# A change to a kernel

A Trainium2 kernel in Tile. Each change is traced through the code before it is run; then its result is given, and at the end why.

## The inputs

From the reference program:

~~~python
D_MODEL = 1024
BATCH = 1
SEQ = 256
DEPTH = 2
HEAD_DIM = 64
BLOCK = 128
A_Q_HEADS = 8
A_KV_HEADS = 2
A_WINDOW = 128
B_Q_HEADS = 8
B_KV_HEADS = 2
CMP_LEN = 32
CMP_STRIDE = 16
CMP_HIDDEN = 128
SLC_LEN = 64
N_SLC = 16
N_LOCAL_SLC = 2
B_WINDOW = 512
D_FF = 2816
CONV_WIDTH = 3
ROPE_THETA = 10000.0
EPS = 1e-6
TINY = 1e-30
A_WIDTH = A_Q_HEADS * HEAD_DIM
A_KV_WIDTH = A_KV_HEADS * HEAD_DIM
B_WIDTH = B_Q_HEADS * HEAD_DIM
B_KV_WIDTH = B_KV_HEADS * HEAD_DIM
N_NSA_GATES = 3 * B_Q_HEADS
IN_SIZES = (A_WIDTH, A_KV_WIDTH, A_KV_WIDTH,
            B_WIDTH, B_KV_WIDTH, B_KV_WIDTH, B_KV_WIDTH, B_KV_WIDTH, B_KV_WIDTH, B_KV_WIDTH,
            N_NSA_GATES, D_MODEL, D_MODEL)
IN_COLS = sum(IN_SIZES)
kernel_name = 'hybrid_swa_sink_nsa_convffn'
_drawn_inputs = setup_inputs
def setup_inputs(seed: int = 0) -> dict:
    key = jax.random.key(seed)
    ks = jax.random.split(key, 20)
    f32 = jnp.float32
    def nrm(k, shape, scale):
        return scale * jax.random.normal(k, shape, f32)
    x = nrm(ks[0], (BATCH, SEQ, D_MODEL), 1.0)
    positions = jnp.broadcast_to(jnp.arange(SEQ, dtype=jnp.int32)[None, :], (BATCH, SEQ))
    return {
        'x': x,
        'positions': positions,
        'attn_pre_gain': 1.0 + nrm(ks[1], (DEPTH, D_MODEL), 0.05),
        'attn_post_gain': 1.0 + nrm(ks[2], (DEPTH, D_MODEL), 0.05),
        'ffn_pre_gain': 1.0 + nrm(ks[3], (DEPTH, D_MODEL), 0.05),
        'ffn_post_gain': 1.0 + nrm(ks[4], (DEPTH, D_MODEL), 0.05),
        'w_in': nrm(ks[5], (DEPTH, D_MODEL, IN_COLS), D_MODEL ** -0.5),
        'attn_sinks': nrm(ks[6], (DEPTH, A_Q_HEADS), 1.0),
        'cmp_pos_emb': nrm(ks[7], (DEPTH, 2, CMP_LEN, HEAD_DIM), 0.1),
        'cmp_w1': nrm(ks[8], (DEPTH, 2, CMP_LEN * HEAD_DIM, CMP_HIDDEN), (CMP_LEN * HEAD_DIM) ** -0.5),
        'cmp_b1': nrm(ks[9], (DEPTH, 2, CMP_HIDDEN), 0.01),
        'cmp_w2': nrm(ks[10], (DEPTH, 2, CMP_HIDDEN, HEAD_DIM), CMP_HIDDEN ** -0.5),
        'w_branch_a': nrm(ks[11], (DEPTH, A_WIDTH, D_MODEL), A_WIDTH ** -0.5),
        'w_branch_b': nrm(ks[12], (DEPTH, B_WIDTH, D_MODEL), B_WIDTH ** -0.5),
        'w_out': nrm(ks[13], (DEPTH, D_MODEL, D_MODEL), D_MODEL ** -0.5),
        'ffn_w_up': nrm(ks[14], (DEPTH, D_MODEL, 2 * D_FF), D_MODEL ** -0.5),
        'ffn_conv_w': nrm(ks[15], (DEPTH, CONV_WIDTH, 2 * D_FF), CONV_WIDTH ** -0.5),
        'ffn_conv_b': nrm(ks[16], (DEPTH, 2 * D_FF), 0.01),
        'ffn_w_down': nrm(ks[17], (DEPTH, D_FF, D_MODEL), D_FF ** -0.5),
    }
def setup_inputs(seed=0):
    import zlib
    import numpy as np
    out = dict(_drawn_inputs(seed))
    spreads = {}
    factors = {'cmp_b1': 5.087, 'ffn_conv_b': 4.811}
    for name, (base, spread) in spreads.items():
        noise = np.random.default_rng([zlib.crc32(name.encode()), seed]).standard_normal(out[name].shape)
        drawn = base * np.exp(spread * noise) if base else spread * noise
        out[name] = __import__('jax').numpy.asarray(drawn.astype(out[name].dtype))
    for name, factor in factors.items():
        out[name] = (out[name] * factor).astype(out[name].dtype)
    return out
~~~

## The kernel

This version passes the check below. Parts that the changes do not touch are left out, as marked.

~~~python
import heapq
import math
from contextlib import ExitStack
import concourse.bass as bass
import concourse.tile as tile
from concourse import mybir
from concourse._compat import with_exitstack
F32 = mybir.dt.float32
F32R = mybir.dt.float32r
I32 = mybir.dt.int32
AF = mybir.ActivationFunctionType
ALU = mybir.AluOpType
AX = mybir.AxisListType
P = 128
T = 256
D = 1024
KD = D // P
DEPTH = 2
DFF = 2816
NJ = DFF // P
EPS = 1e-6
TINY = 1e-30
BIG = 3.0e38
GUARD = 1.0e30
MAGIC = 12582912.0
QKV = 2048
SCALE = 64 ** -0.5
C_ID = 0
C_CAUSAL = 128
C_BAND = 384
C_CMP = 640
C_BD = 672
C_FREQ = 680
C_W = 712
R_GAIN, R_B1, R_POS = 0, 32, 36
R_CW, R_CB = 128, 392
R_N = 480
def r32(ap):
    return ap.bitcast(F32)
MANUAL = None
@with_exitstack
def tile_hybrid_trunk(
    ctx: ExitStack,
    tc: tile.TileContext,
    x, positions, attn_pre_gain, attn_post_gain, ffn_pre_gain, ffn_post_gain,
    w_in, attn_sinks, cmp_pos_emb, cmp_w1, cmp_b1, cmp_w2,
    w_branch_a, w_branch_b, w_out, ffn_w_up, ffn_conv_w, ffn_conv_b, ffn_w_down,
    consts, out,
):
    nc = tc.nc
    act, dve, pool, pe = nc.scalar, nc.vector, nc.gpsimd, nc.tensor
    cp = ctx.enter_context(tc.tile_pool(name="cp", bufs=1))
    wp = ctx.enter_context(tc.tile_pool(name="wp", bufs=4))
    ap_ = ctx.enter_context(tc.tile_pool(name="ap", bufs=1))
    sp = ctx.enter_context(tc.tile_pool(name="sp", bufs=4))
    ps = ctx.enter_context(tc.tile_pool(name="ps", bufs=2, space=bass.MemoryType.PSUM))
    if MANUAL:
        ctx.enter_context(tc.manual_schedule(engines=MANUAL))
    uid = [0]
    def nm(s):
        uid[0] += 1
        return f"{s}_{uid[0]}"
    def bank(tag):
        return ps.tile([P, 512], F32, tag=tag, name=nm(tag))
    def k4(dt=F32):
        return sp.tile([P, D], dt, tag="k4", bufs=3, name=nm("k4"))
    def k2(dt=F32):
        return sp.tile([P, 512], dt, tag="k2", bufs=9, name=nm("k2"))
    def k1(dt=F32):
        return sp.tile([P, T], dt, tag="k1", bufs=11, name=nm("k1"))
    def small(tag, w, bufs=4, dt=F32):
        return sp.tile([P, w], dt, tag=tag, bufs=bufs, name=nm(tag))
    def big8(tag, bufs):
        return ap_.tile([P, KD, T], F32R, tag=tag, bufs=bufs, name=nm(tag))
    def copy(dst, src, scale=1.0):
        act.activation(dst, src, AF.Copy, scale=scale)
    def sub(dst, a, b, eng=None):
        (eng or dve).tensor_tensor(dst, a, b, ALU.subtract)
    clock = [0]
    due = []
    def at(tick, fn):
        heapq.heappush(due, (tick, uid[0], fn))
        uid[0] += 1
    def later(n, fn):
        at(clock[0] + n, fn)
    def run_due():
        while due and due[0][0] <= clock[0]:
            heapq.heappop(due)[2]()
    def part(fn):
        fn()
        clock[0] += 1
        run_due()
    def idle(n):
        for _ in range(n):
            clock[0] += 1
            run_due()
    class Stream:
        def __init__(self):
            self.specs, self.made, self.used = [], [], 0
        def add(self, src, a, b, tag="w", eng=None, ahead=2):
            self.specs.append((src, a, b, tag, eng, ahead))
        def make(self):
# ... lines 103 to 108 left out
            st = wp.tile([P, a, b], F32, tag="st", bufs=4, name=nm("st"))
# ... lines 110 to 115 left out
            if tag == "w":
                hi = wp.tile([P, a, b], F32R, tag="wh", name=nm("wh"))
                lo = wp.tile([P, a, b], F32R, tag="wl", name=nm("wl"))
            elif tag in ("q8", "kB"):
                both = ap_.tile([P, 2, a, b], F32R, tag=tag, bufs=TAGS[tag], name=nm(tag))
                hi, lo = both[:, 0], both[:, 1]
            elif tag == "joint":
                both = wp.tile([P, a, 2, b], F32R, tag="wh", name=nm("wj"))
                hi, lo = both[:, :, 0], both[:, :, 1]
            else:
                hi = ap_.tile([P, a, b], F32R, tag=tag, bufs=TAGS[tag], name=nm(tag))
                lo = ap_.tile([P, a, b], F32R, tag=tag, bufs=TAGS[tag], name=nm(tag))
            copy(hi, st)
            sub(lo, st, r32(hi), eng)
            self.made.append((hi, lo, both))
        def next(self, a, b):
            while len(self.made) < len(self.specs) and len(self.made) <= self.used + self.specs[len(self.made)][5]:
                self.make()
            assert self.specs[self.used][1:3] == (a, b), (self.used, self.specs[self.used][1:3], (a, b))
            self.used += 1
            return self.made[self.used - 1]
    TAGS = {"kB": 1, "sg": 2, "q8": 3}
    W = Stream()
    IN_TILES = [(0, 512), (512, 512), (1536, 512), (2048, 280), (1024, 512), (2328, 384), (2712, 384), (3096, 512), (3608, 512)]
    def stream_layer(l):
        wi = w_in[l].rearrange("(k p) n -> p k n", p=P)
        n = 0
        for i, (c0, w) in enumerate(IN_TILES):
            for c in range(4):
                W.add(wi[:, 2 * c:2 * c + 2, c0:c0 + w], 2, w, eng=pool if (n % 4 == 3 and i > 1) else None,
                      ahead=0 if i == 1 and c < 2 else 2)
                n += 1
            if i == 5:
                for kd in range(2):
                    w1 = cmp_w1[l, kd].rearrange("(pr p) h -> p pr h", p=P)
                    for h in range(4):
                        W.add(w1[:, 4 * h:4 * h + 4, :], 4, P, "joint")
        for wb in (w_branch_a, w_branch_b):
            v = wb[l].rearrange("(k p) n -> p k n", p=P)
# ... lines 155 to 158 left out
        for k in range(8):
            W.add(wo[:, k:k + 1, :], 1, D, {2: "kB", 5: "sg"}.get(k, "w"), ahead=1 if k > 5 else 2)
        wu = ffn_w_up[l].rearrange("(k p) n -> p k n", p=P)
        wd = ffn_w_down[l].rearrange("(j p) n -> p j n", p=P)
        w0 = wu.rearrange("p k (h n) -> p k h n", h=2)[:, :, :, 0:256]
        for c in range(4):
            W.add(w0[:, 2 * c:2 * c + 2], 2, (2, 256), "q8" if c == 0 else "w", ahead=0)
        for j in range(2, NJ + LAG):
            if j < NJ:
                W.add(wu[:, :, j * P:(j + 1) * P], 8, P, ahead=0 if j < 3 else 2)
                W.add(wu[:, :, DFF + j * P:DFF + (j + 1) * P], 8, P, ahead=0 if j < 3 else 2)
            if j >= LAG:
                jj = j - LAG
                W.add(wd[:, jj:jj + 1, :], 1, D, "sg" if jj == NJ - 1 else "kB" if jj == NJ - 2 else "w")
    LAG = 2
    for l in range(DEPTH):
        stream_layer(l)
    X = cp.tile([P, 2, D], F32, name="X")
    xv = x[0].rearrange("(t p) d -> p t d", p=P)
    def gain_tile(which, l):
        g = ap_.tile([P, D], F32, tag="gain", bufs=2, name=nm("gain"))
        nc.sync.dma_start(g, which[l].partition_broadcast(P))
        return g
    cst = cp.tile([P, C_W], F32, name="cst")
# ... lines 183 to 186 left out
    def row_load(start, src):
        n = src.shape[0]
        i = 0
        while i < n:
            r = start + i
            c = min(n - i, P - r % P)
            act.dma_start(rows[r % P:r % P + c, r // P, :], src[i:i + c])
            i += c
    row_load(R_GAIN, attn_pre_gain.rearrange("l (k p) -> (l k) p", p=P))
    act.dma_start(cst[:, P:], consts[:, P:])
    pos_i = cp.tile([P, 2], I32, name="pos_i")
    act.dma_start(pos_i, positions[0].rearrange("(t p) -> p t", p=P), allow_slow_non_contiguous=True)
    sink = cp.tile([P, DEPTH, 8], F32, name="sink")
# ... lines 200 to 203 left out
    ident_r = cp.tile([P, P], F32R, name="ident_r")
# ... lines 205 to 210 left out
    nsink = cp.tile([P, DEPTH, 8], F32, name="nsink")
    neg_half = cp.tile([P, 1], F32, name="neg_half")
    pool.memset(neg_half, -0.5)
    vec = cp.tile([P, R_N], F32, name="vec")
    nc.sync.dma_start(X[:, 1, :], xv[:, 1, :])
    def load_vec(i0, i1):
        b = bank("T")
        w = min(R_N, i1 * P) - i0 * P
        for i in range(i0, i1):
            n = min(P, R_N - i * P)
            pe.transpose(b[:, (i - i0) * P:(i - i0) * P + n], rows[:n, i, :], ident[:n, :n])
        dve.tensor_copy(vec[:, i0 * P:i0 * P + w], b[:, :w])
    def cw(l, c, jj):
        o = R_CW + (l * 3 + c) * 44 + jj
        return vec[:, o:o + 1]
    def cb(l, jj):
        o = R_CB + l * 44 + jj
        return vec[:, o:o + 1]
    VT = [cp.tile([P, 17 * 64], F32R, name=f"VT{i}") for i in range(3)]
    for v in VT:
        pool.memset(r32(v), 0.0)
    tab = cp.tile([P, 4, 2, 64], F32, name="tab")
# ... lines 233 to 256 left out
    def rstd_of(s2):
        r = small("rstd", 1, 8)
        dve.tensor_scalar(r, s2[:, 0:1], s2[:, 1:2], EPS, ALU.add, ALU.add)
        pool.tensor_tensor(r, r, neg_half, ALU.pow)
        return r
    def mean_sq(halves):
        s2 = small("s2", 2, 6)
        j = k4()
        for n, h in enumerate(halves):
            act.activation(j[:, n * 512:(n + 1) * 512], h, AF.Square, scale=1.0 / 32.0, accum_out=s2[:, n:n + 1])
        return s2
    def halves(ap):
        return [ap[:, 0:512], ap[:, 512:1024]]
    def mm3(o, xh, xl, wh, wl, first, last):
        pe.matmul(o, xh, wh, start=first, stop=False, skip_group_check=True)
        pe.matmul(o, xh, wl, start=False, stop=False, skip_group_check=True)
        pe.matmul(o, xl, wh, start=False, stop=last, skip_group_check=True)
    def t4(src, dst_hi, dst_lo):
        b = bank("T")
        for k in range(4):
            pe.transpose(b[:, k * P:(k + 1) * P], src[:, k * P:(k + 1) * P], ident)
        bv = b.rearrange("p (k c) -> p k c", k=4)
        copy(dst_hi, bv)
        sub(dst_lo, bv, r32(dst_hi))
    def t8(src, pair, t):
        tk = slice(t * P, (t + 1) * P)
        for h in range(2):
            t4(src[:, h * 512:(h + 1) * 512], pair[0][:, h * 4:h * 4 + 4, tk], pair[1][:, h * 4:h * 4 + 4, tk])
    def post_norm(t, banks, gain):
        s2 = mean_sq(banks)
        g = [k2(), k2()]
        for n in range(2):
            dve.tensor_tensor(g[n], banks[n], gain[:, n * 512:(n + 1) * 512], ALU.mult)
        r = rstd_of(s2)
        for n in range(2):
            xs = X[:, t, n * 512:(n + 1) * 512]
            dve.scalar_tensor_tensor(xs, g[n], r, xs, ALU.mult, ALU.add)
    def pre_attn(t, pair, gain, rs, delay):
        xg = k4()
        for n in range(2):
            c = slice(n * 512, (n + 1) * 512)
            dve.tensor_tensor(xg[:, c], X[:, t, c], gain[:, c], ALU.mult)
        rs[t] = rstd_of(mean_sq(halves(X[:, t, :])))
        later(delay, lambda: t8(xg, pair, t))
    def pre_attn_first(t, pair, rs):
        tk = slice(t * P, (t + 1) * P)
        for h in range(2):
# ... lines 304 to 312 left out
        rs[t] = rstd_of(mean_sq(halves(X[:, t, :])))
    def attn_layer(l, xp, rs, gains, first):
        xh, xl = xp
        base = clock[0]
        SG = [ap_.tile([P, QKV], F32, tag="sg", bufs=2, name=nm("SG")) for _ in range(2)]
        done = set()
        def in_tile(i, tag, fin, tmajor=False):
# ... lines 320 to 322 left out
            def go(t, c):
                if c not in chs:
                    chs[c] = W.next(2, w)
                ch = chs[c]
                tk = slice(t * P, (t + 1) * P)
                for k in range(2):
                    kk = 2 * c + k
                    mm3(bk[t][:, :w], xh[:, kk, tk], xl[:, kk, tk], ch[0][:, k, :], ch[1][:, k, :], kk == 0, kk == 7)
                if c == 3:
                    fin(t, bk[t])
                if tmajor and t == 1 and c < 2:
                    W.make()
            order = [(t, c) for t in range(2) for c in range(4)] if tmajor else [(t, c) for c in range(4) for t in range(2)]
            for t, c in order:
                part(lambda: go(t, c))
        rq = [None, None]
        last_exp = [None]
        def heads(b, c0, n):
            return b[:, c0:c0 + n * 64].rearrange("p (h d) -> p h d", h=n)
        def rope(src, t, q, h):
            cs, sn = (tab[:, 0, t], tab[:, 1, t]) if q else (tab[:, 2, t], tab[:, 3, t])
            d = k2()[:, 0:h * 64].rearrange("p (h d) -> p h d", h=h)
            e = k2()[:, 0:h * 64].rearrange("p (h d) -> p h d", h=h)
            dve.scalar_tensor_tensor(d, src, rs[t], cs[:, None, :].to_broadcast([P, h, 64]), ALU.mult, ALU.mult)
            for a, b in ((0, 32), (32, 0)):
                dve.scalar_tensor_tensor(e[:, :, a:a + 32], src[:, :, b:b + 32], rs[t],
                                         sn[:, None, a:a + 32].to_broadcast([P, h, 32]), ALU.mult, ALU.mult)
            pool.tensor_tensor(d, d, e, ALU.add)
            return d
        def stack_T(stk, dst, key, n):
            def fn():
                b = bank("T")
                for h in range(4):
                    pe.transpose(b[:, h * P:(h + 1) * P].bitcast(F32R), stk[:, h * P:(h + 1) * P], ident_r)
                copy(dst, b.rearrange("p (h c) -> p h c", h=4) if n == 0 else b.rearrange("p (g s c) -> p g s c", g=2, s=2))
                done.add(key)
            return fn
        def q_rot(qT, t, h0, src, key, delay):
            d = rope(src, t, True, 4)
            stk = k2(F32R)
            sv = stk.rearrange("p (h a d) -> p h a d", h=4, a=2)
            copy(sv[:, :, 0, :], d)
            sub(sv[:, :, 1, :], d, r32(sv[:, :, 0, :]), pool)
            later(delay, stack_T(stk, qT[:, h0:h0 + 4, t * P:(t + 1) * P], key, 0))
        def q_raw(qT, t, h0, src, key, delay):
            if rq[t] is None:
                rq[t] = small("rq", 1)
                pool.tensor_scalar(rq[t], rs[t], -SCALE, None, ALU.mult)
            stk = k2(F32R)
            sv = stk.rearrange("p (h a d) -> p h a d", h=4, a=2)
            copy(sv[:, :, 0, :], src, scale=rq[t])
            dve.scalar_tensor_tensor(sv[:, :, 1, :], src, rq[t], r32(sv[:, :, 0, :]), ALU.mult, ALU.subtract)
            later(delay, stack_T(stk, qT[:, h0:h0 + 4, t * P:(t + 1) * P], key, 0))
        def k_rot(kT, t, src, key, delay):
            rk = rope(src, t, False, 2)
            stk = k2(F32R)
            sv = stk.rearrange("p (g s a d) -> p g s a d", g=2, s=2, a=2)
            kb = rk[:, :, None, :].to_broadcast([P, 2, 2, 64])
            copy(sv[:, :, 0], kb)
            sub(sv[:, :, 1], kb, r32(sv[:, :, 0]))
            later(delay, stack_T(stk, kT[:, :, :, t * P:(t + 1) * P], key, 1))
        def v_split(V, t, src, key):
            vb = V.rearrange("p (b d) -> p b d", d=64)
            vh, vl = vb[:, t * 8 + 1:t * 8 + 6:4, :], vb[:, t * 8 + 3:t * 8 + 8:4, :]
            copy(vh, src, scale=rs[t])
            dve.scalar_tensor_tensor(vl, src, rs[t], r32(vh), ALU.mult, ALU.subtract)
            done.add(key)
        qA, qB, qR = big8("q8", 3), big8("q8", 3), big8("q8", 3)
        kA = ap_.tile([P, 2, 2, T], F32R, tag="kA", name=nm("kA"))
        kB = ap_.tile([P, 2, 2, 2, T], F32R, tag="kB", name=nm("kB"))
        kS, kW = kB[:, 0], kB[:, 1]
        vA, vS, vW = VT
        OB = [[None, None], [None, None]]
        OT = [None, None]
        GE = [None, None]
        NS = [small("ns", 24, 2) for _ in range(2)]
        kvd = [[None, None], [None, None]]
        cc = {}
        def fin_a(t, b):
            q_rot(qA, t, 0, heads(b, 0, 4), ("qA", t, 0), 3)
            q_rot(qA, t, 4, heads(b, 256, 4), ("qA", t, 1), 4)
        def fin_b(t, b):
            k_rot(kA, t, heads(b, 0, 2), ("kA", t), 2)
            v_split(vA, t, heads(b, 128, 2), ("vA", t))
            q_rot(qB, t, 0, heads(b, 256, 4), ("qB", t, 0), 4)
            q_raw(qR, t, 0, heads(b, 256, 4), ("qR", t, 0), 5)
        def fin_c(t, b):
            q_rot(qB, t, 4, heads(b, 0, 4), ("qB", t, 1), 3)
            q_raw(qR, t, 4, heads(b, 0, 4), ("qR", t, 1), 4)
            for kd in range(2):
                kvd[t][kd] = k2()
                dv = kvd[t][kd][:, 0:256].rearrange("p (g a d) -> p g a d", g=2, a=2)
                src = heads(b, 256 + kd * 128, 2)
                copy(dv, src[:, :, None, :].to_broadcast([P, 2, 2, 64]), scale=rs[t])
            if t == 1:
                later(2, lambda: cmp_blocks(0))
                later(3, lambda: cmp_blocks(1))
        def fin_d(t, b):
            k_rot(kS, t, heads(b, 0, 2), ("kS", t), 2)
            v_split(vS, t, heads(b, 128, 2), ("vS", t))
            k_rot(kW, t, heads(b, 256, 2), ("kW", t), 3)
            v_split(vW, t, heads(b, 384, 2), ("vW", t))
        def fin_gate(i):
            c0, w = IN_TILES[i]
            def fin(t, b):
                if i == 3:
                    copy(NS[t], b[:, 0:24], scale=rs[t])
                    copy(SG[t][:, 0:256], b[:, 24:280], scale=rs[t])
                    ge = sp.tile([P, 8, 3], F32, tag="ge", bufs=2, name=nm("ge"))
                    act.activation(ge, NS[t].rearrange("p (h b) -> p h b", b=3), AF.Exp, scale=-1.0)
                    dve.tensor_scalar(ge, ge, 1.0, None, ALU.add)
                    GE[t] = ge
                else:
                    o = c0 - 2072
                    copy(SG[t][:, o:o + w], b[:, :w], scale=rs[t])
            return fin
        class Unit:
            def __init__(self, t, g, br, qT, qn, sets, mask):
                self.t, self.g, self.br, self.qT, self.qn, self.sets, self.mask = t, g, br, qT, qn, sets, mask
                self.ns, self.nk = len(sets), (t + 1) * P
            def scores(self):
                t, g, ns, nk = self.t, self.g, self.ns, self.nk
                assert (self.qn, t, g) in done
                assert all((n, i) in done for _, _, n, _ in self.sets for i in range(t + 1))
# ... lines 447 to 474 left out
            def probs_T(self):
# ... lines 476 to 491 left out
                for s in range(ns):
                    for kb in range(t + 1):
# ... lines 494 to 497 left out
                        copy(ph, b)
                        sub(pl, b, r32(ph))
                        self.ph.append((s, kb, ph, pl))
            def values(self):
# ... lines 502 to 506 left out
                for s, kb, ph, pl in self.ph:
                    V = self.sets[s][1]
                    for par in range(2):
                        c = slice(par * 256, par * 256 + 256)
                        v = []
                        for part_ in range(2):
                            blk = 1 + 2 * ((kb * 2 + g) * 2 + part_) - par
                            v.append(V[:, blk * 64:blk * 64 + P])
                        mm3_(ov, v, ph[:, c], pl[:, c], first)
                        first = False
                done.add(("O", self.br, t, g, self.sets[0][3]))
            def plan(self, tick):
                at(tick, self.scores)
                a = tick + self.d[0]
                at(a, self.probs_T)
                at(a + self.d[1], self.values)
                return a + self.d[1]
            d = (3, 2)
        def mm3_(o, w, ph, pl, first):
            pe.matmul(o, w[0], ph, start=first, stop=False, skip_group_check=True)
            pe.matmul(o, w[1], ph, start=False, stop=False, skip_group_check=True)
            pe.matmul(o, w[0], pl, start=False, stop=True, skip_group_check=True)
        def out_T(br, g):
            if OT[br] is None:
                OT[br] = big8("q8", 3)
            bv = OB[br][g].rearrange("p (k c) -> p k c", k=2)
            ho = OT[br][:, g * 2:g * 2 + 2, :]
            copy(ho, bv)
            sub(OT[br][:, 4 + g * 2:6 + g * 2, :], bv, r32(ho))
        def cmp_blocks(kd):
            M = ap_.tile([P, 8, 18, 5], F32R, tag="M", bufs=2, name=nm("M"))
            cc["M", kd] = M
            pool.memset(r32(M), 0.0)
            b = bank("T")
            for g in range(2):
                for t in range(2):
                    pe.transpose(b[:, (g * 2 + t) * P:(g * 2 + t + 1) * P], kvd[t][kd][:, g * P:(g + 1) * P], ident)
            bv = b.rearrange("p (g c pr two) -> p two pr g c", g=2, c=16, two=2)
            for par in range(2):
                rr = slice(par * 64, par * 64 + 64)
                for g in range(2):
                    ho = M[rr, :, 0:16, g]
                    copy(ho, bv[rr, par, :, g, :])
                    sub(M[rr, :, 0:16, 3 + g], bv[rr, par, :, g, :], r32(ho))
            o = R_POS + (l * 2 + kd) * 16
            pv = vec[:, o:o + 16].rearrange("p (h q) -> p q h", h=2)
            copy(M[:, :, 0:2, 2], pv)
            sub(M[:, :, 2:4, 2], pv, r32(M[:, :, 0:2, 2]))
        def cmp_w2_load(kd):
            w2 = small("w2", 64, 2)
            nc.sync.dma_start(w2, cmp_w2[l, kd])
            w2d = k1(F32R).rearrange("p (s a d) -> p s a d", s=2, a=2)
            w2b = w2[:, None, :].to_broadcast([P, 2, 64])
            copy(w2d[:, 0], w2b)
            sub(w2d[:, 1], w2b, r32(w2d[:, 0]))
            cc["w2", kd] = w2d
        def cmp_hidden(kd):
            M = cc["M", kd]
            hb = bank("S")
            for c in range(4):
                both = W.next(4, P)[2]
                for i in range(4):
                    pr = 4 * c + i
                    o = pr // 8
                    pe.matmul(hb[0:80, 0:256], M[:, pr % 8].rearrange("p c k -> p (c k)")[:, o * 5:o * 5 + 80], both[:, i].rearrange("p s h -> p (s h)"),
                              start=(pr == 0), stop=(pr == 15), skip_group_check=True)
            hv = k1()
            copy(hv[0:80, :], hb[0:80, 0:256])
            cc["hv", kd] = hv
            later(1, lambda: cmp_hidden_T(kd))
        def cmp_hidden_T(kd):
            hv = cc["hv", kd]
            tb = bank("T")
            for i in range(2):
                pe.transpose(tb[:, i * 80:(i + 1) * 80], hv[0:80, i * P:(i + 1) * P], ident[0:80, 0:80])
            hs = small("hs", 160, 2)
            dve.tensor_copy(hs, tb[:, 0:160])
            bs = small("bs", 1, 2)
            b1 = vec[:, R_B1 + l * 2 + kd:R_B1 + l * 2 + kd + 1]
            pool.tensor_tensor(bs, hs[:, 2:3], hs[:, 12:13], ALU.add)
            pool.tensor_tensor(bs, bs, hs[:, 82:83], ALU.add)
            pool.tensor_tensor(bs, bs, b1, ALU.add)
            z, z3 = small("z", 32, 2), small("z3", 32, 2)
            hg = hs.rearrange("p (s c k) -> p s k c", s=2, k=5)
            zg = z.rearrange("p (g c) -> p g c", g=2)
            pool.tensor_scalar(zg, hg[:, 0, 3:5, :], bs, None, ALU.add)
            pool.tensor_tensor(zg, zg, hg[:, 0, 0:2, :], ALU.add)
            pool.tensor_tensor(zg, zg, hg[:, 1, 0:2, :], ALU.add)
            pool.tensor_tensor(z3, z, z, ALU.mult)
            pool.tensor_scalar(z3, z3, 0.044715, 1.0, ALU.mult, ALU.add)
            pool.tensor_tensor(z3, z3, z, ALU.mult)
            cc["z", kd] = (z, z3)
            later(3, lambda: cmp_gelu(kd))
        def cmp_gelu(kd):
            z, z3 = cc["z", kd]
            act.activation(z3, z3, AF.Tanh, scale=math.sqrt(2.0 / math.pi))
            dve.scalar_tensor_tensor(z3, z3, 1.0, z, ALU.add, ALU.mult)
            w2d = cc["w2", kd]
            if kd == 0:
                hh = k1(F32R)[:, 0:64].rearrange("p (s c) -> p s c", s=2)
                copy(hh[:, 0], z3, scale=0.5)
                dve.scalar_tensor_tensor(hh[:, 1], z3, 0.5, r32(hh[:, 0]), ALU.mult, ALU.subtract)
            else:
                zv = z3.rearrange("p (g c) -> p g c", g=2)
                hh = k1(F32R).rearrange("p (s g r c) -> p s g r c", s=2, g=2, r=4)
                for g in range(2):
                    zb = zv[:, g, None, :].to_broadcast([P, 4, 16])
                    copy(hh[:, 0, g], zb, scale=0.5)
                    dve.scalar_tensor_tensor(hh[:, 1, g], zb, 0.5, r32(hh[:, 0, g]), ALU.mult, ALU.subtract)
            def proj():
                o = bank("S")
                if kd == 0:
                    pe.matmul(o[:, 0:64], w2d[:, 0].rearrange("p a d -> p (a d)"), hh.rearrange("p a c -> p (a c)"), start=True, stop=False, skip_group_check=True)
                    pe.matmul(o[:, 0:32], w2d[:, 1].rearrange("p a d -> p (a d)"), hh[:, 0], start=False, stop=True, skip_group_check=True)
                    kc = small("kc", 64, 1)
                    dve.tensor_copy(kc, o[:, 0:64])
                    dve.tensor_tensor(kc[:, 0:32], kc[:, 0:32], kc[:, 32:64], ALU.add)
                    kcs = ap_.tile([P, 2, 2, 16], F32R, tag="kcs", name=nm("kcs"))
                    kcv = kc[:, 0:32].rearrange("p (g c) -> p g c", g=2)
                    copy(kcs[:, :, 0, :], kcv)
                    sub(kcs[:, :, 1, :], kcv, r32(kcs[:, :, 0, :]))
                    cc["k"] = kcs
                    return
                lh = hh[:, 0].rearrange("p g r c -> p (g r c)")
                ll = hh[:, 1].rearrange("p g r c -> p (g r c)")
                mm3(o[:, 0:64], lh, ll, w2d[:, 0, 0, :], w2d[:, 1, 0, :], True, True)
                vr = small("vr", 64, 1)
                vq = small("vq", 64, 1, F32R)
                copy(vq, o[:, 0:64])
                sub(vr, o[:, 0:64], r32(vq))
                vbd = ap_.tile([P, 2, 8, 64], F32R, tag="vbd", name=nm("vbd"))
                bdb = m_bd[:, :, None].to_broadcast([P, 8, 64])
                pool.tensor_tensor(vbd[:, 0], r32(vq)[:, None, :].to_broadcast([P, 8, 64]), bdb, ALU.mult)
                pool.tensor_tensor(vbd[:, 1], vr[:, None, :].to_broadcast([P, 8, 64]), bdb, ALU.mult)
                cc["v"] = vbd
            later(2, proj)
        def cmp_scores(t):
            kcs = cc["k"]
            assert all(("qR", t, i) in done for i in range(2))
            b = bank("S")
            for h in range(8):
                pe.matmul(b[:, h * 32:h * 32 + 32], qR[:, h, t * P:(t + 1) * P], kcs[:, h // 4].rearrange("p s c -> p (s c)"),
                          start=(h == 0), stop=True, skip_group_check=True)
            sm = k1()[:, 0:P].rearrange("p (h c) -> p h c", h=8)
            cc["sm", t] = sm
            mk = m_cmp[:, t * 16:t * 16 + 16]
            bv = b[:, 0:256].rearrange("p (h s c) -> p h s c", h=8, s=2)
            dve.tensor_tensor(sm, bv[:, :, 0, :], mk[:, None, :].to_broadcast([P, 8, 16]), ALU.add)
            dve.tensor_tensor(sm, sm, bv[:, :, 1, :], ALU.add)
            mn, dn = small("cmn", 8, 2), small("cdn", 8, 2)
            dve.tensor_reduce(mn, sm, AX.X, ALU.min)
            dve.tensor_scalar(mn, mn, GUARD, None, ALU.min)
            dve.tensor_tensor(sm, mn[:, :, None].to_broadcast([P, 8, 16]), sm, ALU.subtract)
            last_exp[0] = act.activation(sm, sm, AF.Exp)
            dve.tensor_reduce(dn, sm, AX.X, ALU.add)
            dve.tensor_scalar(dn, dn, TINY, None, ALU.max)
            dve.tensor_tensor(dn, dn, GE[t][:, :, 0], ALU.mult)
            dve.reciprocal(dn, dn)
            dve.tensor_tensor(sm, sm, dn[:, :, None].to_broadcast([P, 8, 16]), ALU.mult)
        def cmp_probs_T():
            b = bank("T")
            for t in range(2):
                pe.transpose(b[:, t * P:(t + 1) * P], cc["sm", t].rearrange("p h c -> p (h c)"), ident)
            ph, pl = k1(F32R), k1(F32R)
            copy(ph, b[:, 0:256])
            sub(pl, b[:, 0:256], r32(ph))
            cc["p"] = ph, pl
        def cmp_values():
            ph, pl = cc["p"]
            vbd = cc["v"]
            for k in range(4):
                o = OB[1][k // 2][:, (k % 2) * 256:(k % 2) * 256 + 256]
                w = [vbd[:, s, 2 * k:2 * k + 2, :].rearrange("p h d -> p (h d)") for s in range(2)]
                mm3_(o, w, ph, pl, False)
        B = lambda k: base + k
        sA, sS, sW = (kA, vA, "kA", 0), (kS, vS, "kS", 1), (kW, vW, "kW", 2)
        for (t, g), tick in zip(((0, 0), (0, 1), (1, 0), (1, 1)), PLAN["A"]):
            e = Unit(t, g, 0, qA, "qA", [sA], m_band).plan(B(tick))
            if t == 1:
                at(max(e, B(PLAN["A"][3])) + 1, lambda g=g: out_T(0, g))
        for g in range(2):
            Unit(0, g, 1, qB, "qB", [sS, sW], m_causal).plan(B(PLAN["B0"][g]))
        for i, (s_, g) in enumerate(((sS, 0), (sS, 1), (sW, 0), (sW, 1))):
            e = Unit(1, g, 1, qB, "qB", [s_], m_causal).plan(B(PLAN["B1"][i]))
        c = B(PLAN["C"])
        at(c, lambda: cmp_scores(0))
        at(c + 1, lambda: cmp_scores(1))
        at(c + 4, cmp_probs_T)
        at(c + 6, cmp_values)
        for g in range(2):
            at(max(c + 6, e) + 1, lambda g=g: out_T(1, g))
        def sigmoids(n):
            with tc.issue_after(last_exp[0].ins):
                for t in range(2):
                    s = SG[t][:, n * D:(n + 1) * D]
                    act.activation(s, s, AF.Sigmoid)
        at(B(max(PLAN["C"] + 1, PLAN["B1"][3])) + 1, lambda: sigmoids(0))
        at(B(74), lambda: sigmoids(1))
        in_tile(0, "mm", fin_a, tmajor=True)
        if first:
# ... lines 707 to 713 left out
        in_tile(5, "mm", fin_gate(5))
        for kd in range(2):
            part(lambda: cmp_hidden(kd))
        for i in range(6, 9):
            in_tile(i, "mm", fin_gate(i))
        gains["attn_post"] = gain_tile(attn_post_gain, l)
        yp = big8("x8", 2), big8("x8", 2)
        def branch(br):
            for n in range(2):
                ch = {}
                for t in range(2):
                    b = bank("mm" if n == 0 else "S")
                    def go(c):
                        if c not in ch:
                            ch[c] = W.next(2, 512)
                        for k in range(2):
                            kk = 2 * c + k
                            tk = slice(t * P, (t + 1) * P)
                            mm3(b, OT[br][:, kk, tk], OT[br][:, 4 + kk, tk], ch[c][0][:, k, :], ch[c][1][:, k, :], kk == 0, kk == 3)
                        if c == 1:
                            s = SG[t][:, br * D + n * 512:br * D + (n + 1) * 512]
                            dve.tensor_tensor(s, b, s, ALU.mult)
                            if br == 1:
                                ya = SG[t][:, n * 512:(n + 1) * 512]
                                dve.tensor_tensor(ya, ya, s, ALU.add)
                                tk = slice(t * P, (t + 1) * P)
                                later(1, lambda: t4(ya, yp[0][:, n * 4:n * 4 + 4, tk], yp[1][:, n * 4:n * 4 + 4, tk]))
                    for c in range(2):
                        part(lambda: go(c))
        branch(0)
        branch(1)
        return yp
    def out_layer(l, yp, gains):
        gains["ffn_pre"] = gain_tile(ffn_pre_gain, l)
        res = [[bank("O"), bank("O")], [bank("S"), bank("S")]]
        hp = big8("q8", 3), big8("q8", 3)
        ch = {}
        def go(t, k):
            if k not in ch:
                ch[k] = W.next(1, D)
            w = ch[k]
            tk = slice(t * P, (t + 1) * P)
            for n in range(2):
                nn = slice(n * 512, (n + 1) * 512)
                mm3(res[t][n], yp[0][:, k, tk], yp[1][:, k, tk], w[0][:, 0, nn], w[1][:, 0, nn], k == 0, k == 7)
            if k == 7:
                after(t)
        def after(t):
            gf = gains["ffn_pre"]
            post_norm(t, res[t], gains["attn_post"])
            xg = k4()
            s2 = mean_sq(halves(X[:, t, :]))
            for n in range(2):
                c = slice(n * 512, (n + 1) * 512)
                dve.tensor_tensor(xg[:, c], X[:, t, c], gf[:, c], ALU.mult)
            r = rstd_of(s2)
            for n in range(2):
                c = slice(n * 512, (n + 1) * 512)
                dve.tensor_scalar(xg[:, c], xg[:, c], r, None, ALU.mult)
            later(5 if t == 0 else 4, lambda: t8(xg, hp, t))
        order = [(0, k) for k in range(6)] + [(1, 0), (1, 1), (0, 6), (1, 2), (0, 7), (1, 3), (1, 4), (1, 5), (1, 6), (1, 7)]
        for t, k in order:
            part(lambda: go(t, k))
            if (t, k) in ((0, 7), (1, 4), (1, 5), (1, 7)):
                W.make()
        return hp
    def ffn_layer(l, hp, gains, last):
        hh, hl = hp
        gains["ffn_post"] = gain_tile(ffn_post_gain, l)
        if not last:
            gains["attn_pre"] = gain_tile(attn_pre_gain, l + 1)
        banks = {}
        def down_bank(t):
            if t not in banks:
                banks[t] = [bank("S" if t == 0 else "O") for _ in range(2)]
            return banks[t]
        def conv(b, jj, half):
            c = k1()
            u = b[:, half * T:(half + 1) * T]
            act.activation(c, u, AF.Identity, bias=cb(l, jj), scale=cw(l, 2, jj))
            dve.scalar_tensor_tensor(c[:, 1:T], u[:, 0:T - 1], cw(l, 1, jj), c[:, 1:T], ALU.mult, ALU.add)
            dve.scalar_tensor_tensor(c[:, 2:T], u[:, 0:T - 2], cw(l, 0, jj), c[:, 2:T], ALU.mult, ALU.add)
            return c
        up_bank, up_w, gs, wdn = {}, {}, {}, {}
        def up(j, half, c0, c1):
            if j not in up_bank:
                up_bank[j] = bank("T" if j % 4 < 2 else "mm")
            if (j, half) not in up_w:
                up_w[j, half] = W.next(8, P)
            wh, wl, _ = up_w[j, half]
            o = up_bank[j][:, half * T + c0:half * T + c1]
            for k in range(8):
                pe.matmul(o, wh[:, k, :], hh[:, k, c0:c1], start=(k == 0), stop=False, skip_group_check=True)
                pe.matmul(o, wh[:, k, :], hl[:, k, c0:c1], start=False, stop=False, skip_group_check=True)
                pe.matmul(o, wl[:, k, :], hh[:, k, c0:c1], start=False, stop=(k == 7), skip_group_check=True)
        def act_gate(j):
            b = up_bank.pop(j)
            ca = conv(b, j, 0)
            cv = conv(b, 22 + j, 1)
            act.activation(ca, ca, AF.Gelu_apprx_tanh)
            dve.tensor_tensor(ca, ca, cv, ALU.mult)
            gh, gl = k1(F32R), k1(F32R)
            copy(gh, ca)
            sub(gl, ca, r32(gh))
            gs[j] = (gh, gl)
        def down(j, t):
            if j not in wdn:
                wdn[j] = W.next(1, D)
            wh, wl, _ = wdn[j]
            gh, gl = gs[j]
            bk = down_bank(t)
            tk = slice(t * P, (t + 1) * P)
            for n in range(2):
                nn = slice(n * 512, (n + 1) * 512)
                mm3(bk[n], gh[:, tk], gl[:, tk], wh[:, 0, nn], wl[:, 0, nn], j == 0, j == NJ - 1)
        ub = {t: bank("mm") for t in range(2)}
        uw = {}
        def up_first(t, c):
            if c not in uw:
                uw[c] = W.next(2, (2, 256))
            tk = slice(t * P, (t + 1) * P)
            for k in range(2):
                kk = 2 * c + k
                mm3(ub[t], hh[:, kk, tk], hl[:, kk, tk], uw[c][0][:, k, :], uw[c][1][:, k, :], kk == 0, kk == 7)
            if t == 1:
                W.make()
            if c == 3:
                us = k2()
                copy(us, ub[t])
                later(1 + t, lambda: up_first_T(t, us))
        def up_first_T(t, us):
            for j in range(2):
                if j not in up_bank:
                    up_bank[j] = bank("T")
                for half in range(2):
                    pe.transpose(up_bank[j][:, half * T + t * P:half * T + (t + 1) * P],
                                 us[:, half * 256 + j * P:half * 256 + (j + 1) * P], ident)
            if t == 1:
                act_gate(0)
                act_gate(1)
        for t in range(2):
            for c in range(4):
                part(lambda: up_first(t, c))
        for j in range(2, NJ):
            for half in range(2):
                part(lambda: up(j, half, 0, T))
            act_gate(j)
            for t in range(2):
                part(lambda: down(j - LAG, t))
        DEF = 2
        tail = [(j, t) for j in range(NJ - LAG, NJ) for t in range(2)]
        tail = [(NJ - 2, 0), (NJ - 1, 0), (NJ - 2, 1), (NJ - 1, 1)]
        rs = [None, None]
        xp = None if last else (big8("x8", 2), big8("x8", 2))
        def after(t):
            post_norm(t, banks[t], gains["ffn_post"])
            if last:
                nc.sync.dma_start(out[0].rearrange("(t p) d -> p t d", p=P)[:, t, :], X[:, t, :])
            else:
                pre_attn(t, xp, gains["attn_pre"], rs, 2 if t == 0 else 4)
        for j, t in tail:
            part(lambda: down(j, t))
            if j == NJ - 1:
                after(t)
        return xp, rs
    PLAN = {"A": (18, 22, 26, 31), "B0": (39, 44), "B1": (49, 53, 57, 61), "C": 66}
    rs = [None, None]
    xp = big8("x8", 2), big8("x8", 2)
    load_vec(0, 1)
    for t in range(2):
        pre_attn_first(t, xp, rs)
    def rope_later():
        pass
    def more_rows():
        row_load(R_CW, ffn_conv_w.rearrange("l c (j p) -> (l c j) p", p=P))
        row_load(R_CB, ffn_conv_b.rearrange("l (j p) -> (l j) p", p=P))
    pool.tensor_scalar(nsink, sink, -1.0, None, ALU.mult)
    rope_tables()
    more_rows()
    later(20, lambda: load_vec(1, 4))
    gains = {}
    for l in range(DEPTH):
        yp = attn_layer(l, xp, rs, gains, l == 0)
        hp = out_layer(l, yp, gains)
        xp, rs = ffn_layer(l, hp, gains, l == DEPTH - 1)
    idle(50)
_INS = ['x', 'positions', 'attn_pre_gain', 'attn_post_gain', 'ffn_pre_gain', 'ffn_post_gain',
        'w_in', 'attn_sinks', 'cmp_pos_emb', 'cmp_w1', 'cmp_b1', 'cmp_w2',
        'w_branch_a', 'w_branch_b', 'w_out', 'ffn_w_up', 'ffn_conv_w', 'ffn_conv_b', 'ffn_w_down']
_OUTS = [((1, 256, 1024), 'float32')]
# ... lines 904 to 920 left out
def kernel(**inputs):
# ... lines 922 to 928 left out
    for name in _INS + ["consts"]:
        a = _np.ascontiguousarray(_constants() if name == "consts" else inputs[name])
        arrays[f"in_{name}_dram"] = a
        args.append(nc.dram_tensor(f"in_{name}_dram", a.shape, _mybir.dt.from_np(a.dtype), kind="ExternalInput").ap())
    for i, (shape, dtype) in enumerate(_OUTS):
        dt = _mybir.dt.from_np(_np.dtype(dtype))
        args.append(nc.dram_tensor(f"out_{i}_dram", shape, dt, kind="ExternalOutput").ap())
# ... lines 936 to 941 left out
~~~

## The check

Each version is built for the chip and then run in the instruction-level simulator with its race detector on. The run must end, and the outputs must be finite and agree with the reference within bounds. A version can fail by a data race, a semaphore race, a deadlock, NaN or inf, wrong values, a read of memory that it has not written, or a refusal by the build. The simulator fills memory that was never written with NaN and refuses most reads of bytes that still belong to an earlier tile. Tile gives a tile its slot at its first write; tiles of one tag take their slots in the order in which the code first writes them, while other ready work may be reordered; a deadlock over slots is found when the kernel is built.

## Change 1, to the kernel above

~~~diff
--- before.py
+++ after.py
@@ -38,6 +38,9 @@
 def r32(ap):
     return ap.bitcast(F32)
 MANUAL = None
+PLAN = {"A": (18, 22, 26, 31), "B0": (39, 44), "B1": (49, 53, 57, 61), "C": 66}
+DL = dict(qa0=3, qa1=4, ka=2, qb0=4, qr0=5, qb1=3, qr1=4, cb0=2, cb1=3, ks=2, kw=3, pT=(3, 3, 2), pv=2, hT=1, ge=3, pj=2,
+          cT=4, cv=6, yT=1, h0=5, h1=4, uf=1, x0=2, x1=4)
 @with_exitstack
 def tile_hybrid_trunk(
     ctx: ExitStack,
@@ -142,7 +145,7 @@
         n = 0
         for i, (c0, w) in enumerate(IN_TILES):
             for c in range(4):
-                W.add(wi[:, 2 * c:2 * c + 2, c0:c0 + w], 2, w, eng=pool if (n % 4 == 3 and i > 1) else None,
+                W.add(wi[:, 2 * c:2 * c + 2, c0:c0 + w], 2, w, eng=pool if (n % 2 == 1 and i > 1) else None,
                       ahead=0 if i == 1 and c < 2 else 2)
                 n += 1
             if i == 5:
@@ -347,7 +350,7 @@
             for a, b in ((0, 32), (32, 0)):
                 dve.scalar_tensor_tensor(e[:, :, a:a + 32], src[:, :, b:b + 32], rs[t],
                                          sn[:, None, a:a + 32].to_broadcast([P, h, 32]), ALU.mult, ALU.mult)
-            pool.tensor_tensor(d, d, e, ALU.add)
+            dve.tensor_tensor(d, d, e, ALU.add)
             return d
         def stack_T(stk, dst, key, n):
             def fn():
@@ -362,7 +365,7 @@
             stk = k2(F32R)
             sv = stk.rearrange("p (h a d) -> p h a d", h=4, a=2)
             copy(sv[:, :, 0, :], d)
-            sub(sv[:, :, 1, :], d, r32(sv[:, :, 0, :]), pool)
+            sub(sv[:, :, 1, :], d, r32(sv[:, :, 0, :]))
             later(delay, stack_T(stk, qT[:, h0:h0 + 4, t * P:(t + 1) * P], key, 0))
         def q_raw(qT, t, h0, src, key, delay):
             if rq[t] is None:
@@ -399,28 +402,28 @@
         kvd = [[None, None], [None, None]]
         cc = {}
         def fin_a(t, b):
-            q_rot(qA, t, 0, heads(b, 0, 4), ("qA", t, 0), 3)
-            q_rot(qA, t, 4, heads(b, 256, 4), ("qA", t, 1), 4)
+            q_rot(qA, t, 0, heads(b, 0, 4), ("qA", t, 0), DL["qa0"])
+            q_rot(qA, t, 4, heads(b, 256, 4), ("qA", t, 1), DL["qa1"])
         def fin_b(t, b):
-            k_rot(kA, t, heads(b, 0, 2), ("kA", t), 2)
+            k_rot(kA, t, heads(b, 0, 2), ("kA", t), DL["ka"])
             v_split(vA, t, heads(b, 128, 2), ("vA", t))
-            q_rot(qB, t, 0, heads(b, 256, 4), ("qB", t, 0), 4)
-            q_raw(qR, t, 0, heads(b, 256, 4), ("qR", t, 0), 5)
+            q_rot(qB, t, 0, heads(b, 256, 4), ("qB", t, 0), DL["qb0"])
+            q_raw(qR, t, 0, heads(b, 256, 4), ("qR", t, 0), DL["qr0"])
         def fin_c(t, b):
-            q_rot(qB, t, 4, heads(b, 0, 4), ("qB", t, 1), 3)
-            q_raw(qR, t, 4, heads(b, 0, 4), ("qR", t, 1), 4)
+            q_rot(qB, t, 4, heads(b, 0, 4), ("qB", t, 1), DL["qb1"])
+            q_raw(qR, t, 4, heads(b, 0, 4), ("qR", t, 1), DL["qr1"])
             for kd in range(2):
                 kvd[t][kd] = k2()
                 dv = kvd[t][kd][:, 0:256].rearrange("p (g a d) -> p g a d", g=2, a=2)
                 src = heads(b, 256 + kd * 128, 2)
                 copy(dv, src[:, :, None, :].to_broadcast([P, 2, 2, 64]), scale=rs[t])
             if t == 1:
-                later(2, lambda: cmp_blocks(0))
-                later(3, lambda: cmp_blocks(1))
+                later(DL["cb0"], lambda: cmp_blocks(0))
+                later(DL["cb1"], lambda: cmp_blocks(1))
         def fin_d(t, b):
-            k_rot(kS, t, heads(b, 0, 2), ("kS", t), 2)
+            k_rot(kS, t, heads(b, 0, 2), ("kS", t), DL["ks"])
             v_split(vS, t, heads(b, 128, 2), ("vS", t))
-            k_rot(kW, t, heads(b, 256, 2), ("kW", t), 3)
+            k_rot(kW, t, heads(b, 256, 2), ("kW", t), DL["kw"])
             v_split(vW, t, heads(b, 384, 2), ("vW", t))
         def fin_gate(i):
             c0, w = IN_TILES[i]
@@ -517,11 +520,10 @@
                 done.add(("O", self.br, t, g, self.sets[0][3]))
             def plan(self, tick):
                 at(tick, self.scores)
-                a = tick + self.d[0]
+                a = tick + DL["pT"][self.ns * self.t + self.ns - 1 if self.t else self.ns - 1]
                 at(a, self.probs_T)
-                at(a + self.d[1], self.values)
-                return a + self.d[1]
-            d = (3, 2)
+                at(a + DL["pv"], self.values)
+                return a + DL["pv"]
         def mm3_(o, w, ph, pl, first):
             pe.matmul(o, w[0], ph, start=first, stop=False, skip_group_check=True)
             pe.matmul(o, w[1], ph, start=False, stop=False, skip_group_check=True)
@@ -573,7 +575,7 @@
             hv = k1()
             copy(hv[0:80, :], hb[0:80, 0:256])
             cc["hv", kd] = hv
-            later(1, lambda: cmp_hidden_T(kd))
+            later(DL["hT"], lambda: cmp_hidden_T(kd))
         def cmp_hidden_T(kd):
             hv = cc["hv", kd]
             tb = bank("T")
@@ -596,7 +598,7 @@
             pool.tensor_scalar(z3, z3, 0.044715, 1.0, ALU.mult, ALU.add)
             pool.tensor_tensor(z3, z3, z, ALU.mult)
             cc["z", kd] = (z, z3)
-            later(3, lambda: cmp_gelu(kd))
+            later(DL["ge"], lambda: cmp_gelu(kd))
         def cmp_gelu(kd):
             z, z3 = cc["z", kd]
             act.activation(z3, z3, AF.Tanh, scale=math.sqrt(2.0 / math.pi))
@@ -639,7 +641,7 @@
                 pool.tensor_tensor(vbd[:, 0], r32(vq)[:, None, :].to_broadcast([P, 8, 64]), bdb, ALU.mult)
                 pool.tensor_tensor(vbd[:, 1], vr[:, None, :].to_broadcast([P, 8, 64]), bdb, ALU.mult)
                 cc["v"] = vbd
-            later(2, proj)
+            later(DL["pj"], proj)
         def cmp_scores(t):
             kcs = cc["k"]
             assert all(("qR", t, i) in done for i in range(2))
@@ -691,10 +693,10 @@
         c = B(PLAN["C"])
         at(c, lambda: cmp_scores(0))
         at(c + 1, lambda: cmp_scores(1))
-        at(c + 4, cmp_probs_T)
-        at(c + 6, cmp_values)
+        at(c + DL["cT"], cmp_probs_T)
+        at(c + DL["cv"], cmp_values)
         for g in range(2):
-            at(max(c + 6, e) + 1, lambda g=g: out_T(1, g))
+            at(max(c + DL["cv"], e) + 1, lambda g=g: out_T(1, g))
         def sigmoids(n):
             with tc.issue_after(last_exp[0].ins):
                 for t in range(2):
@@ -737,7 +739,7 @@
                                 ya = SG[t][:, n * 512:(n + 1) * 512]
                                 dve.tensor_tensor(ya, ya, s, ALU.add)
                                 tk = slice(t * P, (t + 1) * P)
-                                later(1, lambda: t4(ya, yp[0][:, n * 4:n * 4 + 4, tk], yp[1][:, n * 4:n * 4 + 4, tk]))
+                                later(DL["yT"], lambda: t4(ya, yp[0][:, n * 4:n * 4 + 4, tk], yp[1][:, n * 4:n * 4 + 4, tk]))
                     for c in range(2):
                         part(lambda: go(c))
         branch(0)
@@ -770,7 +772,7 @@
             for n in range(2):
                 c = slice(n * 512, (n + 1) * 512)
                 dve.tensor_scalar(xg[:, c], xg[:, c], r, None, ALU.mult)
-            later(5 if t == 0 else 4, lambda: t8(xg, hp, t))
+            later(DL["h0"] if t == 0 else DL["h1"], lambda: t8(xg, hp, t))
         order = [(0, k) for k in range(6)] + [(1, 0), (1, 1), (0, 6), (1, 2), (0, 7), (1, 3), (1, 4), (1, 5), (1, 6), (1, 7)]
         for t, k in order:
             part(lambda: go(t, k))
@@ -840,7 +842,7 @@
             if c == 3:
                 us = k2()
                 copy(us, ub[t])
-                later(1 + t, lambda: up_first_T(t, us))
+                later(DL["uf"] + t, lambda: up_first_T(t, us))
         def up_first_T(t, us):
             for j in range(2):
                 if j not in up_bank:
@@ -870,13 +872,12 @@
             if last:
                 nc.sync.dma_start(out[0].rearrange("(t p) d -> p t d", p=P)[:, t, :], X[:, t, :])
             else:
-                pre_attn(t, xp, gains["attn_pre"], rs, 2 if t == 0 else 4)
+                pre_attn(t, xp, gains["attn_pre"], rs, DL["x0"] if t == 0 else DL["x1"])
         for j, t in tail:
             part(lambda: down(j, t))
             if j == NJ - 1:
                 after(t)
         return xp, rs
-    PLAN = {"A": (18, 22, 26, 31), "B0": (39, 44), "B1": (49, 53, 57, 61), "C": 66}
     rs = [None, None]
     xp = big8("x8", 2), big8("x8", 2)
     load_vec(0, 1)
~~~

### Trace

1. The diff, hunk by hunk.
- Module level: `PLAN` moves out of the function, and the new dict `DL` holds delays.
- `stream_layer`: the `lo` subtract of `W.make` goes to `pool` for `n % 2 == 1` instead of `n % 4 == 3`. It touches tags st, wh, wl.
- `rope`: `d + e` moves from `pool` to `dve` (tag k2).
- `q_rot`: the `sub` into `sv[:, :, 1, :]` moves from `pool` to `dve` (k2, F32R).
- `fin_a` to `fin_d`: literal delays become `DL` entries.
- `Unit.plan`: `self.d[0]` becomes an indexed `DL["pT"]`, `self.d[1]` becomes `DL["pv"]`, and the class attribute `d` is removed. This touches the trace order of `probs_T` and `values`, so PSUM tags and k1/k2 slots.
- `cmp_hidden`, `cmp_hidden_T`, `cmp_gelu`, the C plan, `branch`, `out_layer`, `up_first`, `ffn_layer`: literal delays become `DL` entries.
- The local `PLAN` line is removed.

2. Does any scalar delay change value? Old against new: qa0 3/3, qa1 4/4, ka 2/2, qb0 4/4, qr0 5/5, qb1 3/3, qr1 4/4, cb0 2/2, cb1 3/3, ks 2/2, kw 3/3, pv 2/2, hT 1/1, ge 3/3, pj 2/2, cT 4/4, cv 6/6, yT 1/1, h0 5/5, h1 4/4, uf 1/1, x0 2/2, x1 4/4. All are equal. Every key used in the diff is defined in `DL`. `PLAN` keeps its values and now resolves as a global.

3. Does the `pT` index change any tick? The expression parses as `(ns*t + ns - 1) if t else (ns - 1)`, over the tuple `(3, 3, 2)`.
- A units, `[sA]`, ns = 1: t = 0 gives index 0, delay 3. t = 1 gives 1 + 1 − 1 = 1, delay 3.
- B0 units, `[sS, sW]`, ns = 2, t = 0: index 1, delay 3.
- B1 units, `[s_]`, ns = 1, t = 1: index 1, delay 3.
- Index 2 is never reached. Index 3, which would raise, needs ns = 2 with t = 1, and no `Unit(1, ...)` is built with two sets.
So `probs_T` stays at tick + 3 and `values` at tick + 5. For A the returned `e` is 23, 27, 31, 36; `out_T(0, 0)` lands at max(31, 31) + 1 = 32 and `out_T(0, 1)` at 37. For B1 the last `e` is 66 and `out_T(1, g)` lands at max(72, 66) + 1 = 73. These are the ticks the old `d = (3, 2)` produced.

4. Does removing `d` break another reader? In the printed lines `self.d` appears only in `plan`. The bodies of `scores`, `probs_T` and `values` are partly left out and are not guessed at.

5. Do slot orders change? The number of `at`, `later` and `nm` calls is the same, so `uid` breaks heap ties identically. Every `tile()` call and first write is traced in the same order with the same tag, shape and `bufs`. No SBUF or PSUM allocation grows. What remains is three engine moves.

6. `rope`, the add on `dve`. `d` and `e` are `k2()` tiles in SBUF, fp32, 128 partitions, both starting at partition 0.
- `d` is written whole by the first `scalar_tensor_tensor`.
- `e[:, :, 0:32]` and `e[:, :, 32:64]` are written by the loop over `((0, 32), (32, 0))`, so all 64 columns of each head exist before the add: 256 columns for h = 4, 128 for h = 2.
Is the same-engine read safe? The Trainium skill, in "VectorE: DVE Perf Modes", warns that the drain between two Vector instructions does not protect a read after a write, so a semaphore is needed. The add directly follows the write of `e[:, :, 32:64]`. The kernel holds no hand-written waits, so Tile derives the wait from its access tracking of `d` and `e`. The quadrant hang on that page needs two SBUF inputs starting in different quadrants; both start in quadrant 0. The in-place form `d, d, e` has output equal to input exactly, and `tensor_tensor` has no two-port mode. Its readers on `act`, `copy(sv[:, :, 0, :], d)` and `copy(sv[:, :, 0], kb)`, now wait on `dve` instead of `pool`.

7. `q_rot`, the `sub` on `dve`. Without the fourth argument `eng` is None and `(eng or dve)` picks `dve`. It reads `d` and `r32(sv[:, :, 0, :])`, the latter written by the `copy` one line above, and writes `sv[:, :, 1, :]`, shape [128, 4, 64], in SBUF as F32R. Both inputs are SBUF at partition 0, and the element size is 4 bytes, so offsets of 64 elements are aligned. Together with the `copy`, all 512 columns of `stk` are written before `stack_T` transposes `stk[:, h * P:(h + 1) * P]` for h = 0..3. The subtraction is the same fp32 operation on the same operands.

8. The stream `sub` on `pool`. `n` runs 0..35 with n = 4i + c. Before: c = 3 for i = 2..8, n = 11, 15, …, 35, seven chunks per layer. After: c = 1 and c = 3, n = 9, 11, …, 35, fourteen chunks. Is any operand illegal? `sub(lo, st, r32(hi), eng)` uses `st`, `hi`, `lo`, all from `wp`, which is SBUF. The Trainium skill, in "PSUM — Partial Sum Buffer", bars GpSimd from PSUM only, and none of the three lies there. The new chunks have the shapes of their c = 3 siblings: [128, 2, 512], [128, 2, 280] at i = 3 and [128, 2, 384] at i = 5, 6. `hi` is written by `copy(hi, st)` on the line before; the load of `st` is left out in `make`. The matmul `mm3` reads `ch[1][:, k, :]` under a tracked dependency on the `pool` write.

9. Can the moves close a wait cycle? The `pool` subtract waits for its `hi` and for a `wl` slot (4 slots), freed when the matmuls on the chunk four allocations back finish. With `ahead=2`, `next` makes chunks up to `used + 2`. At used = 9, say, chunk 11 takes the slot of chunk 7, whose matmuls were traced in an earlier `part`. The slot wait therefore points backward in trace order on either engine. In `rope` and `q_rot` each moved instruction depends only on lines traced above it and on a k2 slot taken first by an unmoved instruction (`d` by `dve`, `stk` by the `act` copy). The Trainium skill, in "SBUF — State Buffer", describes the port that VectorE and GpSimd share as a lock held for one instruction, which delays but releases.

10. Neighbours on `pool`. Removing the `rope` add and the `q_rot` subtract drops no hand-written wait, since none exists. The added subtracts read only data from DMA and `act`, not from the preceding `pool` instruction.

11. Weighing. The delay table reproduces every old tick, so trace order, slots and banks are unchanged. The three engine moves use legal SBUF operands written before their first read. The riskiest new access is `dve.tensor_tensor(d, d, e, ALU.add)` directly behind the Vector writes of `e`, closed by the wait that Tile derives from its access tracking. The residual risks are a slot deadlock from a different scheduler order and an unseen use of `self.d`; no printed line shows either. The version is expected to pass.

Verdict before the run: it passes the check (chance of passing: 90 in 100).

### Result

The version passed the check.

## Why change 1 passed

A near version read memory that it had not written, or went out of bounds:

~~~text
RuntimeError: Attempt to read data for sbuf tensor x8_523_2086 (id: 380) accessed memory that's potentially conflicting with
  - x8_2_100 (line 77, id: 19)
~~~

From that version to this one:

~~~diff
--- before.py
+++ after.py
@@ -38,8 +38,8 @@
 def r32(ap):
     return ap.bitcast(F32)
-MANUAL = {mybir.EngineType.PE}
+MANUAL = None
 PLAN = {"A": (18, 22, 26, 31), "B0": (39, 44), "B1": (49, 53, 57, 61), "C": 66}
-DL = dict(qa0=4, qa1=5, ka=3, qb0=5, qr0=6, qb1=4, qr1=5, cb0=3, cb1=4, ks=3, kw=4, pT=(3, 4, 4), pv=2, hT=2, ge=4, pj=3,
-          cT=4, cv=6, yT=2, h0=5, h1=4, uf=2, x0=2, x1=4)
+DL = dict(qa0=3, qa1=4, ka=2, qb0=4, qr0=5, qb1=3, qr1=4, cb0=2, cb1=3, ks=2, kw=3, pT=(3, 3, 2), pv=2, hT=1, ge=3, pj=2,
+          cT=4, cv=6, yT=1, h0=5, h1=4, uf=1, x0=2, x1=4)
 @with_exitstack
 def tile_hybrid_trunk(
@@ -146,5 +146,5 @@
         for i, (c0, w) in enumerate(IN_TILES):
             for c in range(4):
-                W.add(wi[:, 2 * c:2 * c + 2, c0:c0 + w], 2, w, eng=pool if (n % 4 == 3 and i > 1) else None,
+                W.add(wi[:, 2 * c:2 * c + 2, c0:c0 + w], 2, w, eng=pool if (n % 2 == 1 and i > 1) else None,
                       ahead=0 if i == 1 and c < 2 else 2)
                 n += 1
~~~

The most fragile place is the deferred transpose in `branch`: `later(DL["yT"], lambda: t4(ya, yp[0][:, n * 4:n * 4 + 4, tk], ...))`. `ya` and `tk` are local to each `go` call, but `n` belongs to the loop of `branch` and is read when the lambda runs. The deciding rule comes from the code: `part` runs `fn()`, then `clock[0] += 1`, then `run_due()`. With `yT=1` the lambda fires inside the same `part`, while `n` is unchanged. The old literal 1 protected this line, and `DL` keeps that value.

The near version has `yT=2`. The lambda set at n = 0, t = 1, c = 1 fires at the end of the next `part`, when n is 1. It writes chunks 4:8, so `yp[0]` and `yp[1]` at `[:, 0:4, 128:256]` are never written. `out_layer` reads chunk 0 there in `go(1, 0)`.

Tag x8 has 2 slots, so those bytes still belong to the `xp` pair. This fits the message: a read of `x8_523_2086` conflicting with `x8_2_100`, likely a `yp` tile and an `xp` tile. The message names no instruction. `yT=2` alone, without the near version's other delays and `MANUAL` setting, was not run. On a chip the read would take stale data (not run).

The trace in hindsight. Step 2 decided it, with "yT 1/1", together with step 3, where every reachable `pT` index gives 3.

Step 11 ranked the `dve` add as the riskiest access. The trace never saw that `yT` above 1 breaks the late-bound `n` in `branch`, so it closed that risk only by matching values.

Step 4 rested on left-out bodies. Step 10's "only data from DMA and `act`" assumed the unseen load of `st`. Step 9's example assumed the left-out `in_tile` calls.

The pass settles two open doubts: no unseen use of `self.d` broke the build, and the build found no slot deadlock.

To carry over. When delays of deferred callbacks are moved into a table or retuned, compare each value with the old one. For each lambda, check whether it reads a loop variable that advances before the new tick, since a late-bound index writes the wrong slice and leaves the right one unwritten.
